# A change to a kernel

A Trainium2 kernel in raw Bass. Each change is traced through the code before it is run; then its result is given, and at the end why.

## The inputs

From the reference program:

~~~python
D_MODEL = 1024
BATCH = 1
SEQ = 256
DEPTH = 2
CTX_LEN = 256
GRID_W = 64
Q_BLOCK = 128
ROPE_THETA = 10000.0
EPS = 1e-6
F_GROUPS = 4
F_GROUP_DIM = 128
F_WIDTH = F_GROUPS * F_GROUP_DIM
MLA_HEADS = 8
MLA_Q_RANK = 256
MLA_KV_RANK = 256
MLA_NOPE_DIM = 64
MLA_ROPE_DIM = 32
MLA_QK_DIM = MLA_NOPE_DIM + MLA_ROPE_DIM
MLA_V_DIM = 64
MLA_WIDTH = MLA_HEADS * MLA_V_DIM
GQA_HEADS = 8
GQA_KV_HEADS = 2
GQA_GROUP = GQA_HEADS // GQA_KV_HEADS
GQA_HEAD_DIM = 64
GQA_WIDTH = GQA_HEADS * GQA_HEAD_DIM
GQA_KV_WIDTH = GQA_KV_HEADS * GQA_HEAD_DIM
N_BRANCHES = 3
D_FF = 4 * D_MODEL
N_MOD = 6
KV_COLS = MLA_KV_RANK + MLA_ROPE_DIM + 2 * GQA_KV_WIDTH
KV_SPLITS = (MLA_KV_RANK, MLA_KV_RANK + MLA_ROPE_DIM, MLA_KV_RANK + MLA_ROPE_DIM + GQA_KV_WIDTH)
REST_SPLITS = (F_WIDTH, F_WIDTH + MLA_Q_RANK, F_WIDTH + MLA_Q_RANK + GQA_WIDTH)
IN_COLS = KV_COLS + F_WIDTH + MLA_Q_RANK + GQA_WIDTH + N_BRANCHES * D_MODEL
D_FF_2 = 2816
NSA_HEADS = 8
NSA_GROUPS = 2
NSA_DH = 64
def setup_inputs(seed=0):
    out = dict(first_inputs(seed))
    for name, value in second_inputs(seed + 1).items():
        if name != "x":
            out[name + "_2"] = value
    return out
def setup_inputs(seed=0):
    import zlib
    import numpy as np
    out = dict(_drawn_inputs(seed))
    spreads = {}
    factors = {'ctx': 6.179,
     'b_ada': 4.541,
     'b_gate': 8.0,
     'mla_q_g': 8.0,
     'mla_kv_g': 8.0,
     'w_uq': 5.197,
     'w_uk': 5.846,
     'gqa_q_g': 8.0,
     'gqa_k_g': 8.0,
     'cmp_pos_k_2': 4.296,
     'gla_a_b_2': 2.969}
    for name, (base, spread) in spreads.items():
        noise = np.random.default_rng([zlib.crc32(name.encode()), seed]).standard_normal(out[name].shape)
        drawn = base * np.exp(spread * noise) if base else spread * noise
        out[name] = __import__('jax').numpy.asarray(drawn.astype(out[name].dtype))
    for name, factor in factors.items():
        out[name] = (out[name] * factor).astype(out[name].dtype)
    return out
~~~

## The kernel

This version passes the check below. Parts that the changes do not touch are left out, as marked.

~~~python
from contextlib import ExitStack, contextmanager
import concourse.bass as bass
from concourse import mybir
F32 = mybir.dt.float32
F32R = mybir.dt.float32r
ALU = mybir.AluOpType
ACT = mybir.ActivationFunctionType
AX = mybir.AxisListType.X
P = 128
D = 1024
KD = D // P
CTX, SEQ = 256, 256
TOK = CTX + SEQ
# ... lines 14 to 17 left out
MODS = 6 * D // P
HEADS, NOPE, ROPE, HD = 8, 64, 32, 64
# ... lines 20 to 22 left out
MLA_SCALE = float(NOPE + ROPE) ** -0.5
GQA_SCALE = float(HD) ** -0.5
FF2 = 2816
FT = FF2 // P
NCMP, CMP_STRIDE, CMP_BLOCK = 15, 16, 32
# ... lines 28 to 35 left out
BANKS = 8
# ... lines 37 to 59 left out
def shape_constants():
# ... lines 61 to 77 left out
    norm = 1.0 / np.sqrt(P * SEQ)
# ... lines 79 to 85 left out
    cols = np.tile(np.arange(grid_w), SEQ // grid_w).astype(np.float32)
# ... lines 87 to 114 left out
class Tally:
# ... lines 116 to 118 left out
        self.bank = 0
    def value(self, name, off=0, div=1):
        v = (self.count.get(name, 0) + off) // div
        for reg, per in self.regs:
            n = per.get(name, 0)
            assert n % div == 0, (name, n)
            if n:
                v = reg * (n // div) + v
        return v
    def next(self, name, n=1):
        self.count[name] = self.count.get(name, 0) + n
        return self.value(name)
    def take(self):
        b = self.bank
        self.bank = (b + 1) % BANKS
        return b, self.next(f"bank{b}")
    def last(self):
        b = (self.bank - 1) % BANKS
        return b, self.value(f"bank{b}")
# ... lines 138 to 142 left out
    def loop(self, reg, times, per):
# ... lines 144 to 148 left out
        before = dict(self.count)
# ... lines 150 to 152 left out
        added = {n: v - before.get(n, 0) for n, v in self.count.items() if v != before.get(n, 0)}
# ... lines 154 to 157 left out
class Chip:
    def __init__(self, nc, ctx):
        def sb(name, n, dtype=F32):
            return ctx.enter_context(nc.sbuf_tensor(name, [P, n], dtype))
        def both(name, n):
            with nc.sbuf_tensor(name, [P, n], F32) as plain:
# ... lines 164 to 169 left out
        self.xT = sb("xT", KD * TOK)[:, :].rearrange("p (k t) -> p k t", k=KD)
        hbuf, hbuf_r = both("hT", 2 * KD * TOK)
        def halves(n):
# ... lines 173 to 175 left out
        self.bias = hbuf[:, at:at + 2 * P * HEADS].rearrange("p (h u) -> p h u", h=HEADS)
# ... lines 177 to 184 left out
        self.mods = sb("mods", LAYERS * 2 * MODS)[:, :].rearrange("p (m s) -> p m s", s=2)
# ... lines 186 to 188 left out
        self.arena, self.arena_r = both("arena", ARENA)
# ... lines 190 to 196 left out
        self.ps = ctx.enter_context(nc.psum_tensor("ps", [P, BANKS, 512], F32))
# ... lines 198 to 201 left out
        self.bank_done = [sem(f"bank_done{b}") for b in range(BANKS)]
        self.bank_read = [sem(f"bank_read{b}") for b in range(BANKS)]
        self.sem = {name: sem(name) for name in (
# ... lines 205 to 211 stand in the diff
            "act2_split", "blocks_split", "small_in", "minus_abs_z", "log1p_ready", "decay_ready", "edecay", "edecay_used", "gla_in",
            "gla_out", "cmp_max", "cmp_exp", "cmp_prob", "nsa_max", "nsa_exp", "nsa_prob", "merge_in",
            "merged")}
    def area(self, at, *dims, rounded=False):
        n = 1
        for d in dims:
            n *= d
        v = (self.arena_r if rounded else self.arena)[:, at:at + n]
        if len(dims) == 1:
            return v
        names = "abcd"[:len(dims)]
        return v.rearrange(f"p ({' '.join(names)}) -> p {' '.join(names)}", **dict(zip(names[1:], dims[1:])))
    def split(self, hi, lo, *dims):
        return self.area(hi, *dims, rounded=True), self.area(lo, *dims, rounded=True)
    def moved(self, result):
        return self.bank_read[result[0]], result[1]
# ... lines 228 to 230 left out
    def vec(self, name, j):
        t, r, _ = VEC[name]
        return self.vecT[:, bass.ds(t * P + r + j, 1)]
def cut(v, *at):
    return v[0][at], v[1][at]
ALL = slice(None)
# ... lines 237 to 243 left out
STD_CKV = 8
FIN_HI, OM_HI, OG_HI, MIXED, TMP_M, GATES = 0, 2048, 4096, 6144, 10240, PROBT
MIXED_HI = 0
SQ, MEAN, STD, PLAIN = 0, 4096, 4608, 5120
HID, HID_HI, HID_SLOTS = 0, 4 * KD * TOK, 4
A2, A2_HI, SILU2, SQ2, STD2, PLAIN2 = 0, 5632, 11264, 12288, 14336, 14592
(QA, KSLC, KWIN, VSLC, VWIN, GA, DCH, KCMP, VCMP, HIDK, ALR, OA, PCT, PROB2, PROBT2, QB, KB, KIN, Z, T1, VB,
 RB, OB) = (0, 1024, 1280, 1536, 1792, 2048, 2096, 2112, 2128, 2256, 2320, 2576, 3600, 4112, 5648,
            7184, 8208, 9232, 10256, 11280, 12304, 14352, 16400)
STATE, SQO = PROB2, KB
OA_HI, OB_HI, MIXED2, MIXED2_HI, MGATE, TMP2 = STATE, STATE + 1024, VB, RB, KB, QB
XN, VN, TABLE, HOT, HOTC = 0, 4096, 4480, 4608, 5120
SH1, SC1, G1, SH2, SC2, G2 = (KD * j for j in range(6))
HALVES = [(0, CTX), (CTX, TOK)]
ADA_FIRST = 8
# ... lines 259 to 268 stand in the diff
    "dve": {**PER_BANK, "dve_step": 63, "h_rounded": 3 * KD, "log1p_ready": 1, "edecay": 3, "cmp_exp": 1,
            "nsa_exp": HEADS},
# ... lines 271 to 274 left out
def build(nc, W, out, scratch, copies):
    with ExitStack() as ctx:
        k = Chip(nc, ctx)
        S, ps, area = k.sem, k.ps, k.area
        ident, ones, pair = k.col("ident"), k.col("ones"), k.col("pair")
# ... lines 280 to 299 left out
        plain = area(PLAIN, KD, TOK)
# ... lines 301 to 318 left out
        act2, act2_split = area(A2, FT, SEQ), k.split(A2_HI, A2, FT, SEQ)
        plain2 = area(PLAIN2, KD, SEQ)
        oa_split, ob_split = k.split(OA_HI, OA, 4, SEQ), k.split(OB_HI, OB, KD, SEQ)
# ... lines 322 to 327 stand in the diff
            return area(HID_HI, HID_SLOTS, TOK if l == 0 else SEQ)[:, j % HID_SLOTS, :]
        def hidden(l):
# ... lines 330 to 332 left out
        def _(sp):
            T = Tally()
            def slot():
                s, _, n = T.panel()
                if not (isinstance(n, int) and n <= SLOTS):
                    sp.wait_ge(k.panel_begun, n - SLOTS + 1)
                return s
            def load(s, parts):
                for j, (dst, src) in enumerate(parts):
                    last = j == len(parts) - 1
                    sp.dma_start(dst, src).then_inc(
# ... lines 344 to 486 left out
            sp.wait_ge(k.bank_read[0], 1)
            sp.dma_start(scratch, k.bias_row).then_inc(S["row_out"], 16)
            sp.wait_ge(S["row_out"], 16)
            sp.dma_start(copies, scratch.unsqueeze(0).broadcast_to([P, HEADS, 512])).then_inc(S["row_copied"], 16)
# ... lines 491 to 493 left out
            for l, first in ((0, ADA_FIRST), (1, 0)):
                times = (MODS // 2 - first) // 4
                with sp.Fori(0, times) as i, T.loop(i, times, {"panel": 4}):
                    for j in range(4):
                        ada(l, (first + j) * 256, i, 1024)
            mix_and_mlp(0)
            project(1)
# ... lines 501 to 507 stand in the diff
                ffn(l, "ffn1")
                second_mixer(l)
                ffn(l, "ffn2")
            sp.wait_ge(S["out_ready"], 4)
            sp.dma_start(out[0].rearrange("(t p) d -> p t d", p=P), area(0, 2, D)).then_inc(S["out_done"], 16)
            sp.wait_ge(S["out_done"], 16)
        @block.tensor
        def _(pe):
            T = Tally()
            def bank():
                b, n = T.take()
                if not (isinstance(n, int) and n == 1):
                    pe.wait_ge(k.bank_read[b], n - 1)
                return b
# ... lines 522 to 529 left out
            def products(o, pairs, start=True, stop=True):
                passes = []
                for a, b in pairs:
                    passes += [(a[0], b[0]), (a[0], b[1]), (a[1], b[0])] if isinstance(a, tuple) else [(a, b)]
                for j, (lhsT, rhs) in enumerate(passes):
                    mm = pe.matmul(o, lhsT, rhs, start=start and j == 0, stop=stop and j == len(passes) - 1,
                                   skip_group_check=True)
                    if fresh[0]:
                        mm.then_inc(k.panel_begun, 1)
                        fresh[0] = False
                return mm
            def result(n, pairs):
                b = bank()
                products(ps[:, b, 0:n], pairs).then_inc(k.bank_done[b], 1)
                return T.last()
# ... lines 545 to 575 left out
            def modulation():
                b = bank()
                for j in range(2):
                    w = view(panel(), 0, KD, 256)
                    mm = products(ps[0:2, b, j * 256:j * 256 + 256], [(cut(k.silu_split, ALL, kt, ALL), cut(w, ALL, kt, ALL))
# ... lines 581 to 583 left out
            def mods_turned(row, group):
                pe.wait_ge(*k.moved(row))
                b = bank()
                for t in range(4):
# ... lines 588 to 599 stand in the diff
                for c in range(2):
                    w = view(panel(), 0, KD, 256)
                    for m in range(2):
                        b = bank()
                        for kt in range(KD):
                            if c == 0 and m == 0:
                                pe.wait_ge(S["h_ready"], T.next("h_ready"))
                            mm = products(ps[:, b, 0:TOK], tile(w, m, h, every)[kt:kt + 1], kt == 0, kt == KD - 1)
# ... lines 608 to 610 left out
                for t in range(4):
                    mm = products(ps[:, b, t * P:t * P + P],
                                  [(cut(h, ALL, kt, slice(t * P, t * P + P)), cut(w, ALL, kt, slice(0, P)))
                                   for kt in range(KD)])
                mm.then_inc(k.bank_done[b], 1)
                result(n, tile(w, 1, h, cols))
# ... lines 617 to 739 left out
            def mix_out(cols):
                n = cols.stop - cols.start
                for j in range(4):
                    w = view(panel(), 0, KD, 256)
                    for m in range(2):
                        b = bank()
                        for kt in range(KD):
                            if j == 0 and m == 0 and kt % 2 == 0:
                                pe.wait_ge(S["mixed_split"], T.next("mixed_split"))
                            mm = products(ps[:, b, 0:n], tile(w, m, mixed_split, cols)[kt:kt + 1], kt == 0, kt == KD - 1)
                        mm.then_inc(k.bank_done[b], 1)
                return T.last()
            def mlp(l, cols):
                n = cols.stop - cols.start
                def up(first=False):
                    for j in range(4):
                        w = view(panel(), 0, KD, 256)
                        for m in range(2):
                            b = bank()
                            for kt in range(KD):
                                if first and j == 0 and m == 0:
                                    pe.wait_ge(S["h_ready"], T.next("h_ready"))
                                mm = products(ps[:, b, 0:n], tile(w, m, k.h, cols)[kt:kt + 1], kt == 0, kt == KD - 1)
                            mm.then_inc(k.bank_done[b], 1)
                up(first=True)
                with pe.Fori(0, 3) as i, T.loop(i, 3, {"panel": 4, "tiles": 8}):
                    up()
                _, hid_lo, hid_hi = hidden(l)
                bs = []
                for kt in range(4 * KD):
                    if kt % 2 == 0:
                        w = view(panel(), 0, 2, D)
                    pe.wait_ge(S["hid_split"], T.next("hid_split"))
                    x = hid_hi[:, kt % HID_SLOTS, :], hid_lo[:, kt, :]
                    for m in range(KD):
                        if kt == 0:
                            bs.append(bank())
                        mm = products(ps[:, bs[m], 0:n], [(cut(w, ALL, kt % 2, slice(m * P, m * P + P)), x)],
                                      kt == 0, kt == 4 * KD - 1)
                        if kt == 4 * KD - 1:
                            mm.then_inc(k.bank_done[bs[m]], 1)
# ... lines 781 to 787 stand in the diff
                before, rows = rows, modulation()
                mods_turned(before, group - 1)
# ... lines 790 to 816 stand in the diff
                        w = view(panel(), 0, KD, 256)
                        for m in range(2):
                            b = bank()
                            for kt in range(KD):
                                if first and x == 0 and m == 0:
                                    pe.wait_ge(S["h_ready"], T.next("h_ready"))
                                mm = products(ps[:, b, 0:SEQ], tile(w, m, h2, ALL)[kt:kt + 1], kt == 0, kt == KD - 1)
                            mm.then_inc(k.bank_done[b], 1)
                pair(first=True)
                with pe.Fori(0, 5) as i, T.loop(i, 5, {"panel": 4, "tiles": 8}):
# ... lines 827 to 829 left out
                for kt in range(FT):
                    if kt % 2 == 0:
                        w = view(panel(), 0, 2, D)
                        pe.wait_ge(S["act2_split"], T.next("act2_split"))
# ... lines 834 to 840 left out
            def wide(panels=2):
# ... lines 842 to 975 left out
            def linear_attention():
# ... lines 977 to 1012 left out
                sq = area(SQO, KD, SEQ)
# ... lines 1014 to 1019 left out
            def merge():
                ready = T.next("merge_in")
# ... lines 1022 to 1066 left out
        def _(act):
# ... lines 1068 to 1073 left out
            def split():
                s, rounds, _ = T.panel()
                act.wait_ge(k.panel_landed[s], rounds * LAND)
                act.activation(k.ring_hi[s][:, :], k.ring[s][:, :], ACT.Copy).then_inc(k.hi_ready[s], 1)
            skip(2)
            act.wait_ge(*k.moved(skip(1)))
            for s, name in enumerate(("c_ctx", "c")):
                t, r, n = VEC[name]
                ins = act.activation(k.silu_c[:, :, s], k.vecT[:, t * P + r:t * P + r + n], ACT.Silu)
            ins.then_inc(S["silu_plain"], 1)
            act.wait_ge(S["silu_plain"], T.next("silu_plain"))
            act.activation(k.silu_split[0], k.silu_c, ACT.Copy).then_inc(S["silu_rounded"], 1)
# ... lines 1086 to 1088 left out
            def modulation(group):
                for _ in range(2):
                    split()
# ... lines 1092 to 1111 stand in the diff
                for m in range(2):
                    b, v = T.take()
                    act.wait_ge(k.bank_done[b], v)
                    act.activation(ckv[:, m, :], ps[:, b, 0:TOK], ACT.Copy).then_inc(k.bank_read[b], 1)
                act.wait_ge(*k.moved(T.last()))
                act.activation(sqk[:, SQ_CKV:SQ_CKV + 2, :], ckv, ACT.Square).then_inc(S["squared_qk"], 1)
                split()
                for x in (kr, kg):
                    b, v = T.take()
                    act.wait_ge(k.bank_done[b], v)
                    act.activation(x, ps[:, b, 0:TOK], ACT.Copy).then_inc(k.bank_read[b], 1)
                act.wait_ge(*k.moved(T.last()))
                act.activation(sqk[:, SQ_KG, :], kg, ACT.Square).then_inc(S["squared_qk"], 1)
# ... lines 1125 to 1127 left out
                act.activation(vg, ps[:, b, :].rearrange("p (t c) -> p t c", t=4),
                               ACT.Copy).then_inc(k.bank_read[b], 1)
# ... lines 1130 to 1196 left out
            def attention(l):
                todo = units(l)
                pv = None
                for u in range(len(todo) + 2):
# ... lines 1201 to 1204 left out
                    if u < len(todo):
# ... lines 1206 to 1210 left out
                        for q, (b, v) in enumerate(tiles):
                            act.wait_ge(k.bank_done[b], v)
                            act.activation(prob[:, buf, q, 0:n], ps[:, b, 0:n], ACT.Exp,
                                           bias=k.stat[:, 8 * buf + q:8 * buf + q + 1],
                                           scale=MLA_SCALE if kind == "m" else GQA_SCALE,
# ... lines 1216 to 1227 left out
            def branches(l, cols, attended):
# ... lines 1229 to 1232 left out
                for c in range(2):
                    for g in range(3):
                        for m in range(4):
# ... lines 1236 to 1241 left out
                            act.activation(gate(m)[:, cols], ps[:, b, 0:n], ACT.Sigmoid,
                                           bias=k.vec("b_gate", (l * 3 + g) * KD + 4 * c + m)).then_inc(k.bank_read[b], 1)
                        split()
                        skip(4)
            def mix_out(cols):
                act.wait_ge(S["gated"], T.next("gated", KD))
                for j in range(4):
                    two = slice(2 * j, 2 * j + 2)
                    act.activation(mixed_split[0][:, two, cols], mixed[:, two, cols], ACT.Copy) \
                        .then_inc(S["mixed_rounded"], 1)
                for j in range(4):
                    split()
                    skip(2)
            def mlp(l, cols):
                hid, _, hid_hi = hidden(l)
                def up():
                    for j in range(4):
                        split()
                        for m in range(2):
                            used = (T.bank + BANKS - HID_SLOTS) % BANKS
                            act.wait_ge(k.bank_read[used], T.value(f"bank{used}"))
                            b, v = T.take()
                            act.wait_ge(k.bank_done[b], v)
                            act.activation(relu(l, 2 * j + m), ps[:, b, 0:TOK if l == 0 else SEQ], ACT.Relu) \
                                .then_inc(S["relu_ready"], 1)
# ... lines 1267 to 1281 stand in the diff
                if group >= 1:
                    skip(1)
# ... lines 1284 to 1290 stand in the diff
                heads(cols)
# ... lines 1292 to 1302 stand in the diff
                b, v = T.take()
                act.wait_ge(k.bank_done[b], v)
                act.activation(area(STD2, SEQ), ps[:, b, 0:SEQ],
                               ACT.Sqrt, scale=1.0 / D, bias=eps).then_inc(k.bank_read[b], 1)
                if halved:
                    for kt in range(KD):
                        act.wait_ge(S["h_plain"], T.next("h_plain"))
                        act.activation(k.h2[0][:, kt, :], plain2[:, kt, :], ACT.Copy).then_inc(S["h_rounded"], 1)
# ... lines 1311 to 1321 left out
                with act.Fori(0, 5) as i, T.loop(i, 5, {"panel": 4, "tiles": 8}):
# ... lines 1323 to 1426 left out
            def sparse_attention():
# ... lines 1428 to 1431 left out
                for u in range(HEADS + 2):
                    if u < HEADS:
# ... lines 1434 to 1436 left out
                        for j in range(4):
# ... lines 1438 to 1440 left out
                            ins = act.activation(p, p, ACT.Exp, bias=k.stat[:, 16 * buf + j:16 * buf + j + 1],
# ... lines 1442 to 1456 left out
            def linear_attention():
# ... lines 1458 to 1470 left out
                for hp in range(2):
                    b, v = T.take()
                    act.wait_ge(k.bank_done[b], v)
                    act.activation(t1[:, 2 * hp:2 * hp + 2, :], ps[:, b, :].rearrange("p (h c) -> p h c", h=2),
                                   ACT.Sqrt, scale=1.0 / DV, bias=eps).then_inc(k.bank_read[b], 1)
            def merge():
# ... lines 1477 to 1488 left out
                        split()
                        skip(2)
# ... lines 1491 to 1512 stand in the diff
                for g in range(2):
                    b, v = T.take()
                    act.wait_ge(k.bank_done[b], v)
                    act.activation(outT[:, t, g * 512:g * 512 + 512], ps[:, b, :], ACT.Copy) \
                        .then_inc(S["out_ready"], 1)
        @block.vector
        def _(dve):
# ... lines 1520 to 1524 left out
            def over(v, dims):
                return v.broadcast_to(dims)
# ... lines 1527 to 1533 left out
           "p (q n h) -> p q h n", q=2, n=NCMP)) \
# ... lines 1535 to 1537 left out
            for t, r in enumerate(VEC_ROWS):
                ins = dve.tensor_copy(k.vecT[:, t * P:t * P + r], ps[:, b, t * P:t * P + r])
            ins.then_inc(k.bank_read[b], 1)
            for kt in range(KD):
                b, v = T.take()
                dve.wait_ge(k.bank_done[b], v)
                dve.tensor_copy(k.xT[:, kt, :], ps[:, b, :]).then_inc(k.bank_read[b], 1)
            dve.wait_ge(*k.moved(T.last()))
            dve.wait_ge(S["silu_rounded"], T.next("silu_rounded"))
            dve.tensor_tensor(k.silu_split[1], k.silu_c, k.silu_split[0], ALU.subtract).then_inc(S["silu_split"], 1)
            def modulation(group):
                t, r, _ = VEC["b_ada"]
                four = slice(4 * group, 4 * group + 4)
                b, v = T.take()
                dve.wait_ge(k.bank_done[b], v)
                bias = k.vecT[:, t * P + r + four.start:t * P + r + four.stop]
                dve.tensor_tensor(k.mods[:, four, :], ps[:, b, 0:8].rearrange("p (m s) -> p m s", s=2),
                                  over(bias.unsqueeze(2), [P, 4, 2]), ALU.add).then_inc(k.bank_read[b], 1)
            def scales(rows):
                dve.wait_ge(*k.moved(T.last()))
                for sc in rows:
                    ins = dve.tensor_scalar(k.mods[:, sc:sc + KD, :], k.mods[:, sc:sc + KD, :], 1.0, None, ALU.add)
                ins.then_inc(S["dve_step"], 1)
                dve.wait_ge(S["dve_step"], T.next("dve_step"))
# ... lines 1562 to 1600 stand in the diff
                    if u < todo:
                        b, v = T.take()
# ... lines 1603 to 1607 left out
            def qk_norm(l, cols):
                every = slice(0, TOK)
                for x, std, name, col, tiles, cs in (
                        (ckv, STD_CKV, "mla_kv_g", 2 * l, 2, every), (kg.unsqueeze(1), SQ_KG, "gqa_k_g", l, 1, every),
                        (cq, SQ_CQ, "mla_q_g", 2 * l, 2, cols)):
                    dve.wait_ge(*k.moved(skip(1)))
                    r = sqk[:, std, cs]
                    dve.reciprocal(r, r).then_inc(S["dve_step"], 1)
                    dve.wait_ge(S["dve_step"], T.next("dve_step"))
                    for j in range(tiles):
                        ins = dve.scalar_tensor_tensor(x[:, j, cs], x[:, j, cs], k.vec(name, col + j), r,
                                                       ALU.mult, ALU.mult)
                    ins.then_inc(S["normed"], 1)
# ... lines 1621 to 1629 left out
                ins = dve.scalar_tensor_tensor(x, x, k.vec("gqa_q_g", l), r, ALU.mult, ALU.mult)
                ins.then_inc(S["normed"], 1)
                dve.wait_ge(S["normed"], T.next("normed", 4))
            def rope():
                skip(4 + 4 + 4 + 2)
                todo = rotated
                for j, (name, x) in enumerate(todo):
# ... lines 1637 to 1641 left out
                    ins = dve.tensor_tensor(x[:, CTX:TOK], x[:, CTX:TOK], cos, ALU.mult)
                ins.then_inc(S["dve_step"], 1)
                dve.wait_ge(S["dve_step"], T.next("dve_step"))
                for j, (name, x) in enumerate(todo):
                    ins = dve.tensor_tensor(x[:, CTX:TOK], x[:, CTX:TOK], area(ROT + j * SEQ, SEQ), ALU.add)
                ins.then_inc(S["roped"], 1)
            def attention(l):
                todo = units(l)
                score, out_of = {}, {}
                def moved(u):
                    kind, half, c, a = todo[u]
                    b, n = out_of[u // 2]
                    dve.wait_ge(k.bank_done[b], n)
                    o = om if kind == "m" else og
                    dve.tensor_copy(o[:, c, slice(*HALVES[half])], ps[:, b, 0:SEQ]).then_inc(k.bank_read[b], 1)
                for u in range(len(todo) + 2):
# ... lines 1658 to 1667 left out
                    if 1 <= u <= len(todo):
# ... lines 1669 to 1673 left out
                        for q in range(2):
                            p = prob[:, buf, q, 0:n]
                            ins = dve.tensor_scalar(p, p, rsum[:, q:q + 1], None, ALU.mult)
                        ins.then_inc(S["prob_ready"], 1)
                        skip(2)
                    if u < len(todo):
                        buf, n = u % 2, HALVES[todo[u][1]][1]
                        nmax = k.stat[:, 8 * buf:8 * buf + 2]
                        for q, (b, v) in enumerate(score[u]):
                            dve.wait_ge(k.bank_done[b], v)
                            ins = dve.tensor_reduce(nmax[:, q:q + 1], ps[:, b, 0:n], AX, ALU.max, negate=True)
                        ins.then_inc(S["dve_step"], 1)
                        dve.wait_ge(S["dve_step"], T.next("dve_step"))
                        scale = MLA_SCALE if todo[u][0] == "m" else GQA_SCALE
# ... lines 1688 to 1691 left out
            def branches(cols):
# ... lines 1693 to 1715 left out
                for j in range(4):
                    two = slice(2 * j, 2 * j + 2)
                    dve.wait_ge(S["mixed_rounded"], T.next("mixed_rounded"))
                    dve.tensor_tensor(mixed_split[1][:, two, cols], mixed[:, two, cols], mixed_split[0][:, two, cols],
                                      ALU.subtract).then_inc(S["mixed_split"], 1)
            def residual(tile, b, cols, halves, g):
                for s in halves:
                    c0, c1 = HALVES[s]
                    x = k.xT[:, tile, c0:c1]
                    ins = dve.scalar_tensor_tensor(x, ps[:, b, c0 - cols.start:c1 - cols.start],
                                                   k.mods[:, g + tile, s:s + 1], x, ALU.mult, ALU.add)
                return ins
# ... lines 1728 to 1732 left out
            scales((SC1,))
            for l in range(LAYERS):
                cols = slice(0 if l == 0 else CTX, TOK)
# ... lines 1736 to 1742 stand in the diff
                rope()
                attention(l)
                branches(cols)
                for m in range(KD):
                    b, v = T.take()
# ... lines 1748 to 1755 stand in the diff
                hid, hid_lo, hid_hi = hidden(l)
                def squared(j, o):
                    b, v = T.take()
                    dve.wait_ge(S["relu_ready"], T.next("relu_ready"))
                    dve.tensor_tensor(o, relu(l, j), ps[:, b, 0:n], ALU.mult).then_inc(k.bank_read[b], 1)
                for j in range(8):
                    squared(j, hid[:, j, :])
                with dve.Fori(0, 3) as i, T.loop(i, 3, {"tiles": 8, "relu_ready": 8}):
                    for j in range(8):
                        squared(j, hid[:, bass.ds(i * 8 + (8 + j), 1), :].rearrange("p o n -> p (o n)"))
                for kt in range(4 * KD):
                    dve.wait_ge(S["hid_rounded"], T.next("hid_rounded"))
                    dve.tensor_tensor(hid_lo[:, kt, :], hid[:, kt, :], hid_hi[:, kt % HID_SLOTS, :], ALU.subtract) \
                        .then_inc(S["hid_split"], 1)
                for m in range(KD):
                    b, v = T.take()
# ... lines 1772 to 1778 stand in the diff
            dve.wait_ge(S["dve_step"], T.next("dve_step"))
            dve.memset(chain.rearrange("p (n i) -> p n i", i=CHUNK)[:, :, 0:1], 0.0).then_inc(S["dve_step"], 1)
            dve.wait_ge(S["dve_step"], T.next("dve_step"))
            dve.wait_ge(S["bias_in"], 16)
            def rms(name, l):
                std = area(STD2, SEQ)
                dve.wait_ge(*k.moved(skip(1)))
                dve.reciprocal(std, std).then_inc(S["dve_step"], 1)
                dve.wait_ge(S["dve_step"], T.next("dve_step"))
                if l is None:
                    for kt in range(KD):
                        ins = dve.scalar_tensor_tensor(plain2[:, kt, :], y[:, kt, :], k.vec(name, kt), std, ALU.mult, ALU.mult)
                    ins.then_inc(S["final_ready"], 1)
                    return
                for kt in range(KD + 2):
                    if kt < KD:
                        dve.scalar_tensor_tensor(plain2[:, kt, :], y[:, kt, :], k.vec(name, l * KD + kt), std,
                                                 ALU.mult, ALU.mult).then_inc(S["h_plain"], 1)
                    if kt >= 2:
                        dve.wait_ge(S["h_rounded"], T.next("h_rounded"))
# ... lines 1799 to 1801 left out
                dve.tensor_scalar(hi, x, 1.0, None, ALU.mult).then_inc(S["dve_step"], 1)
# ... lines 1803 to 1825 left out
            def in_projections(l):
                skip(4)
                for x, name in enumerate(("cmp_pos_k_2", "cmp_pos_v_2")):
                    t, r, _ = VEC[name]
                    for g in range(2):
                        b, v = T.take()
                        dve.wait_ge(k.bank_done[b], v)
                        for half in range(2):
                            at = slice(HD * half, HD * half + HD)
                            src = ps[at, b, 0:SEQ].rearrange("p (n j e) -> p e j n", j=JP // 2, e=2)
                            for s in range(2):
                                pos = k.vecT[at, bass.ds(l * JP + (t * P + r + s * JP // 2), JP // 2)]
                                ins = dve.tensor_tensor(
# ... lines 1839 to 1853 left out
                dve.scalar_tensor_tensor(z, z, 0.0, t1, ALU.min, ALU.subtract).then_inc(S["dve_step"], 1)
# ... lines 1855 to 1863 left out
                dve.tensor_tensor(kin, kb, z, ALU.mult).then_inc(S["dve_step"], 1)
# ... lines 1865 to 1871 left out
            def sparse_attention():
# ... lines 1873 to 1882 left out
                wide = [P, 2, HEADS, NCMP]
                dve.tensor_reduce(st, pc, AX, ALU.max).then_inc(S["dve_step"], 1)
# ... lines 1885 to 1888 left out
                dve.tensor_reduce(st, pc, AX, ALU.add).then_inc(S["dve_step"], 1)
# ... lines 1890 to 1892 left out
                dve.tensor_tensor(st, st, heads3[:, :, :, 0], ALU.mult).then_inc(S["dve_step"], 1)
# ... lines 1894 to 1897 left out
                dve.tensor_tensor(pc, pc, over(st.unsqueeze(3), wide), ALU.mult).then_inc(S["cmp_prob"], 1)
                out_of = {}
                def moved(u):
                    b, n = out_of[u // 2]
                    dve.wait_ge(k.bank_done[b], n)
                    dve.tensor_copy(oa[:, u // 2, :], ps[:, b, 0:SEQ]).then_inc(k.bank_read[b], 1)
                for u in range(HEADS + 2):
# ... lines 1905 to 1908 left out
                    if 1 <= u <= HEADS:
# ... lines 1910 to 1916 left out
                        dve.tensor_tensor(two, two, heads3[:, :, h, 1:3], ALU.mult).then_inc(S["dve_step"], 1)
                        dve.wait_ge(S["dve_step"], T.next("dve_step"))
                        for j in range(4):
# ... lines 1920 to 1922 left out
                            ins = dve.tensor_scalar(p, p, sums[:, j:j + 1], None, ALU.mult)
# ... lines 1924 to 2006 left out
                        dve.tensor_tensor(m, m, tmp, ALU.add).then_inc(S["dve_step"], 1)
# ... lines 2008 to 2048 left out
~~~

## The check

Each version is built for the chip and then run in the instruction-level simulator with its race detector on. The run must end, and the outputs must be finite and agree with the reference within bounds. A version can fail by a data race, a semaphore race, a deadlock, NaN or inf, wrong values, a read of memory that it has not written, or a refusal by the build. The simulator fills memory that was never written with NaN and refuses most reads of bytes that still belong to an earlier tile.

## Change 1, to the kernel above

~~~diff
--- before.py
+++ after.py
@@ -205,7 +205,7 @@
             "act_step", "dve_step",
             "const_in", "vec_in", "tok_in", "table_in", "neg_row", "silu_plain", "silu_rounded", "silu_split", "row_out",
             "row_copied", "bias_in", "final_ready", "out_ready", "out_done",
-            "x_ready", "y_ready", "centred", "squared", "h_plain", "h_rounded", "h_ready",
+            "x_ready", "y_ready", "centred", "squared", "scaled", "h_plain", "h_rounded", "h_ready",
             "mods_ready", "squared_qk", "normed", "latent_rounded", "latent_split", "roped", "row_max", "prob_ready",
             "branch_rounded", "branch_split", "gated", "mixed_rounded", "mixed_split", "relu_ready", "hid_rounded", "hid_split",
             "hid_used",
@@ -259,10 +259,9 @@
 ADA = LAYERS * MODS // 2
 PANELS_1, PANELS_2 = 176, 108
 N_VEC = len(VEC) + 2
-LAST_DOWN = 2
 PER_BANK = {f"bank{b}": 31 for b in range(BANKS)}
 PER_LAYER = {
-    "pe": {**PER_BANK, "panel": PANELS_2, "squared": 3, "h_ready": 3 * KD, "act2_split": FT, "small_in": 48, "blocks_split": 2, "cmp_prob": 1,
+    "pe": {**PER_BANK, "panel": PANELS_2, "squared": 3 * KD, "h_ready": 3 * KD, "act2_split": FT, "small_in": 48, "blocks_split": 2, "cmp_prob": 1,
            "nsa_prob": HEADS, "gla_in": 1, "gla_out": 1, "merge_in": 1, "merged": 4},
     "act": {**PER_BANK, "panel": PANELS_2, "act_step": 1, "h_plain": 3 * KD, "minus_abs_z": 1, "decay_ready": 2,
             "edecay_used": 1, "cmp_max": 1, "nsa_max": HEADS},
@@ -322,6 +321,9 @@
         mixed2, mixed2_split = area(MIXED2, KD, SEQ), k.split(MIXED2_HI, MIXED2, KD, SEQ)
         rotated = ([("rot32", kr), ("rot64", kg)] + [("rot32", qr[:, j, :]) for j in range(2)]
                    + [("rot64", qg[:, c, :]) for c in range(4)])
+        def modulated(sc, sh, halves):
+            return lambda kt: [(slice(*HALVES[s]), k.mods[:, sc + kt, s:s + 1], k.mods[:, sh + kt, s:s + 1])
+                               for s in halves]
         def gate(m):
             return area(GATES + m * TOK, TOK)
         def relu(l, j):
@@ -501,7 +503,7 @@
             mix_and_mlp(1)
             assert T.count["panel"] == PANELS_1, T.count["panel"]
             sp.wait_ge(S["row_copied"], 16)
-            sp.wait_ge(S["y_ready"], 1)
+            sp.wait_ge(S["y_ready"], KD)
             sp.dma_start(k.bias, bass.AP(copies.tensor, P - 1, [[512 * HEADS - 1, P], [512, HEADS], [1, 2 * P]])) \
                 .then_inc(S["bias_in"], 16)
             with sp.Fori(0, LAYERS) as l, T.loop(l, LAYERS, {"panel": PANELS_2}):
@@ -588,12 +590,24 @@
                     mm = pe.transpose(ps[:, b, 2 * t:2 * t + 2], k.mod_rows[group % 2][:, t * P:t * P + P],
                                       ident[0:2, 0:2])
                 mm.then_inc(k.bank_done[b], 1)
-            def norm(cols):
+            def last_results():
+                return [((T.bank + kt) % BANKS, T.value(f"bank{(T.bank + kt) % BANKS}")) for kt in range(KD)]
+            def norm(cols, added):
                 n = cols.stop - cols.start
-                result(n, [(ones, k.xT[:, kt, cols]) for kt in range(KD)])
-                pe.wait_ge(S["squared"], T.next("squared"))
+                b = bank()
+                for kt in range(KD):
+                    if added:
+                        pe.wait_ge(*k.moved(added[kt]))
+                    else:
+                        pe.wait_ge(S["x_ready"], T.next("x_ready"))
+                    mm = products(ps[:, b, 0:n], [(ones, k.xT[:, kt, cols])], kt == 0, kt == KD - 1)
+                mm.then_inc(k.bank_done[b], 1)
                 sq = area(SQ, KD, TOK)
-                result(n, [(ones, sq[:, kt, cols]) for kt in range(KD)])
+                b = bank()
+                for kt in range(KD):
+                    pe.wait_ge(S["squared"], T.next("squared"))
+                    mm = products(ps[:, b, 0:n], [(ones, sq[:, kt, cols])], kt == 0, kt == KD - 1)
+                mm.then_inc(k.bank_done[b], 1)
             def project(cols):
                 n = cols.stop - cols.start
                 h, every = k.h, slice(0, TOK)
@@ -781,7 +795,7 @@
                     if kt < 4 * KD - HID_SLOTS:
                         mm.then_inc(S["hid_used"], 1)
                 return T.last()
-            x_moved = T.last()
+            x_moved = last_results()
             pe.wait_ge(S["silu_split"], T.next("silu_split"))
             rows = modulation()
             for group in range(1, ADA_FIRST // 2):
@@ -790,27 +804,25 @@
             mods_turned(rows, group)
             for l in range(LAYERS):
                 cols = slice(0 if l == 0 else CTX, TOK)
-                if l == 0:
-                    pe.wait_ge(*k.moved(x_moved))
-                else:
-                    pe.wait_ge(S["x_ready"], T.next("x_ready"))
-                norm(slice(0, TOK))
+                norm(slice(0, TOK), x_moved if l == 0 else None)
                 fourier(l, project(cols))
                 qk_norm(cols)
                 rope(heads(cols))
                 attention(l)
                 branches(cols)
-                pe.wait_ge(*k.moved(mix_out(cols)))
-                norm(cols)
-                pe.wait_ge(S["x_ready"], T.next("x_ready"))
-                norm(cols)
-                pe.wait_ge(*k.moved(mlp(l, cols)))
-                norm(cols)
+                mix_out(cols)
+                norm(cols, last_results())
+                norm(cols, None)
+                mlp(l, cols)
+                norm(cols, last_results())
             h2 = k.h2
             def rms():
-                pe.wait_ge(S["squared"], T.next("squared"))
                 sq = area(SQ2, KD, SEQ)
-                result(SEQ, [(ones, sq[:, kt, :]) for kt in range(KD)])
+                b = bank()
+                for kt in range(KD):
+                    pe.wait_ge(S["squared"], T.next("squared"))
+                    mm = products(ps[:, b, 0:SEQ], [(ones, sq[:, kt, :])], kt == 0, kt == KD - 1)
+                mm.then_inc(k.bank_done[b], 1)
             def ffn():
                 def pair(first=False):
                     for x in range(2):
@@ -1092,20 +1104,29 @@
                 b, v = T.take()
                 act.wait_ge(k.bank_done[b], v)
                 act.activation(k.mod_rows[group % 2], ps[0:2, b, :], ACT.Copy).then_inc(k.bank_read[b], 1)
-            def norm(centred, cols, halved=False):
+            def norm(centred, cols, affine=None):
                 n = cols.stop - cols.start
                 skip(1)
-                act.wait_ge(S["centred"], T.next("centred"))
-                act.activation(area(SQ, KD, TOK)[:, :, cols], centred[:, :, cols], ACT.Square) \
-                    .then_inc(S["squared"], 1)
+                for kt in range(KD):
+                    act.wait_ge(S["centred"], T.next("centred"))
+                    act.activation(area(SQ, KD, TOK)[:, kt, cols], centred[:, kt, cols], ACT.Square) \
+                        .then_inc(S["squared"], 1)
                 b, v = T.take()
                 act.wait_ge(k.bank_done[b], v)
                 act.activation(area(STD, TOK)[:, cols], ps[:, b, 0:n],
                                ACT.Sqrt, scale=1.0 / D, bias=eps).then_inc(k.bank_read[b], 1)
-                if halved:
-                    for kt in range(KD):
-                        act.wait_ge(S["h_plain"], T.next("h_plain"))
-                        act.activation(k.h[0][:, kt, cols], centred[:, kt, cols], ACT.Copy).then_inc(S["h_rounded"], 1)
+                if affine:
+                    for kt in range(KD + 1):
+                        if kt < KD:
+                            act.wait_ge(S["scaled"], T.next("scaled"))
+                            for part, scale, shift in affine(kt):
+                                ins = act.activation(centred[:, kt, part], centred[:, kt, part], ACT.Identity,
+                                                     scale=scale, bias=shift)
+                            ins.then_inc(S["h_plain"], 1)
+                        if kt >= 1:
+                            act.wait_ge(S["h_plain"], T.next("h_plain"))
+                            act.activation(k.h[0][:, kt - 1, cols], centred[:, kt - 1, cols], ACT.Copy) \
+                                .then_inc(S["h_rounded"], 1)
             def project(cols):
                 n = cols.stop - cols.start
                 split()
@@ -1267,15 +1288,13 @@
                 up()
                 with act.Fori(0, 3) as i, T.loop(i, 3, {"panel": 4, "tiles": 8}):
                     up()
-                last = T.last()
+                act.wait_ge(*k.moved(T.last()))
                 for kt in range(4 * KD):
-                    if kt % 2 == 0 and (l == 0 or kt < 4 * KD - 4):
-                        split()
-                    if kt == 0:
-                        act.wait_ge(*k.moved(last))
                     if kt >= HID_SLOTS:
                         act.wait_ge(S["hid_used"], T.next("hid_used"))
                     act.activation(hid_hi[:, kt % HID_SLOTS, :], hid[:, kt, :], ACT.Copy).then_inc(S["hid_rounded"], 1)
+                    if kt % 2 == 1 and (l == 0 or kt < 4 * KD - 4):
+                        split()
                 skip(KD)
             for group in range(ADA_FIRST // 2):
                 modulation(group)
@@ -1284,7 +1303,8 @@
             skip(1)
             for l in range(LAYERS):
                 cols = slice(0 if l == 0 else CTX, TOK)
-                norm(plain, slice(0, TOK), halved=True)
+                halves, mod = (0, 1) if l == 0 else (1,), l * MODS
+                norm(plain, slice(0, TOK), modulated(mod + SC1, mod + SH1, (0, 1)))
                 project(cols)
                 fourier(l)
                 qk_norm(cols)
@@ -1292,11 +1312,14 @@
                 branches(l, cols, attention(l))
                 mix_out(cols)
                 norm(k.xT, cols)
-                norm(plain, cols, halved=True)
+                norm(plain, cols, modulated(mod + SC2, mod + SH2, halves))
                 mlp(l, cols)
                 norm(k.xT, cols)
             def rms(halved=True, split_first=False):
-                act.activation(area(SQ2, KD, SEQ), y, ACT.Square).then_inc(S["squared"], 1)
+                for kt in range(KD):
+                    b = (T.bank + kt) % BANKS
+                    act.wait_ge(k.bank_read[b], T.value(f"bank{b}"))
+                    act.activation(area(SQ2, KD, SEQ)[:, kt, :], y[:, kt, :], ACT.Square).then_inc(S["squared"], 1)
                 if split_first:
                     split()
                     split()
@@ -1491,22 +1514,17 @@
                 for _ in range(4):
                     split()
                     skip(2)
-            act.wait_ge(S["y_ready"], T.next("y_ready"))
+            act.wait_ge(S["y_ready"], T.next("y_ready", KD))
             with act.Fori(0, LAYERS) as l, T.loop(l, LAYERS, PER_LAYER["act"]):
-                act.wait_ge(k.bank_read[LAST_DOWN], T.value(f"bank{LAST_DOWN}"))
                 rms(split_first=True)
                 ffn(ahead=True)
-                act.wait_ge(*k.moved(T.last()))
                 rms()
                 in_projections()
                 sparse_attention()
                 linear_attention()
                 merge()
-                act.wait_ge(*k.moved(T.last()))
                 rms()
                 ffn(ahead=False)
-                assert T.last()[0] == LAST_DOWN, T.last()
-            act.wait_ge(*k.moved(T.last()))
             rms(halved=False)
             outT = area(0, 2, D)
             for t in range(2):
@@ -1562,39 +1580,32 @@
             def norm(dst, cols, affine, ready):
                 n = cols.stop - cols.start
                 mean, std = area(MEAN, TOK)[:, cols], area(STD, TOK)[:, cols]
-                wide = [P, KD, n]
                 b, v = T.take()
                 dve.wait_ge(k.bank_done[b], v)
                 dve.tensor_scalar(mean, ps[:, b, 0:n], 1.0 / D, None, ALU.mult).then_inc(k.bank_read[b], 1)
                 dve.wait_ge(*k.moved(T.last()))
-                d = dst[:, :, cols]
-                dve.tensor_tensor(d, k.xT[:, :, cols], over(mean.unsqueeze(1), wide), ALU.subtract) \
-                    .then_inc(S["centred"], 1)
+                for kt in range(KD):
+                    dve.tensor_tensor(dst[:, kt, cols], k.xT[:, kt, cols], mean, ALU.subtract).then_inc(S["centred"], 1)
                 dve.wait_ge(*k.moved(skip(1)))
                 dve.reciprocal(std, std).then_inc(S["dve_step"], 1)
                 dve.wait_ge(S["dve_step"], T.next("dve_step"))
-                dve.tensor_tensor(d, d, over(std.unsqueeze(1), wide), ALU.mult).then_inc(S["dve_step"], 1)
-                dve.wait_ge(S["dve_step"], T.next("dve_step"))
                 for kt in range(KD + 2):
+                    d = dst[:, kt % KD, cols]
                     if kt < KD:
-                        for part, scale, shift in affine(kt):
-                            o = dst[:, kt, part]
-                            ins = dve.tensor_scalar(o, o, scale, shift, ALU.mult, ALU.add)
-                        if ready == "h_ready":
-                            ins.then_inc(S["h_plain"], 1)
-                        elif kt == KD - 1:
-                            ins.then_inc(S[ready], 1)
-                    if kt >= 2 and ready == "h_ready":
+                        dve.tensor_tensor(d, d, std, ALU.mult).then_inc(S["scaled" if affine is None else "dve_step"], 1)
+                    if affine is None and kt >= 2:
                         dve.wait_ge(S["h_rounded"], T.next("h_rounded"))
                         dve.tensor_tensor(k.h[1][:, kt - 2, cols], dst[:, kt - 2, cols], k.h[0][:, kt - 2, cols],
                                           ALU.subtract).then_inc(S["h_ready"], 1)
-                if ready != "h_ready":
-                    dve.wait_ge(S[ready], T.next(ready))
-            def modulated(sc, sh, halves):
-                return lambda kt: [(slice(*HALVES[s]), k.mods[:, sc + kt, s:s + 1], k.mods[:, sh + kt, s:s + 1])
-                                   for s in halves]
-            def gained(name, l, cols):
-                return lambda kt: [(cols, k.vec(f"{name}_g", l * KD + kt), k.vec(f"{name}_b", l * KD + kt))]
+                    if affine is not None and 1 <= kt <= KD:
+                        dve.wait_ge(S["dve_step"], T.next("dve_step"))
+                        gain, bias = affine(kt - 1)
+                        o = dst[:, kt - 1, cols]
+                        dve.tensor_scalar(o, o, gain, bias, ALU.mult, ALU.add).then_inc(S[ready], 1)
+                if affine is not None:
+                    dve.wait_ge(S[ready], T.next(ready, KD))
+            def gained(name, l):
+                return lambda kt: (k.vec(f"{name}_g", l * KD + kt), k.vec(f"{name}_b", l * KD + kt))
             def fourier(l):
                 todo = 8 if l == 0 else 4
                 for u in range(todo + 1):
@@ -1736,7 +1747,7 @@
                 n = cols.stop - cols.start
                 halves = (0, 1) if l == 0 else (1,)
                 mod = l * MODS
-                norm(plain, slice(0, TOK), modulated(mod + SC1, mod + SH1, (0, 1)), "h_ready")
+                norm(plain, slice(0, TOK), None, "h_ready")
                 skip(4 + 1 + 2 + 4 + 4)
                 fourier(l)
                 qk_norm(l, cols)
@@ -1748,8 +1759,8 @@
                     dve.wait_ge(k.bank_done[b], v)
                     residual(m, b, cols, halves, mod + G1).then_inc(k.bank_read[b], 1)
                 dve.wait_ge(*k.moved(T.last()))
-                norm(k.xT, cols, gained("ln1", l, cols), "x_ready")
-                norm(plain, cols, modulated(mod + SC2, mod + SH2, halves), "h_ready")
+                norm(k.xT, cols, gained("ln1", l), "x_ready")
+                norm(plain, cols, None, "h_ready")
                 x = k.xT[:, :, cols]
                 dve.tensor_scalar(x, x, ALPHA, None, ALU.mult).then_inc(S["dve_step"], 1)
                 dve.wait_ge(S["dve_step"], T.next("dve_step"))
@@ -1772,7 +1783,7 @@
                     dve.wait_ge(k.bank_done[b], v)
                     residual(m, b, cols, halves, mod + G2).then_inc(k.bank_read[b], 1)
                 dve.wait_ge(*k.moved(T.last()))
-                norm(k.xT, cols, gained("ln2", l, cols), "x_ready" if l == 0 else "y_ready")
+                norm(k.xT, cols, gained("ln2", l), "x_ready" if l == 0 else "y_ready")
             dve.memset(chain, 1.0)
             dve.memset(k.p_cmp, 0.0)
             dve.memset(k.hid_v, 0.0).then_inc(S["dve_step"], 1)
~~~

### Trace

1. The diff, hunk by hunk.
   - Semaphore list: adds `scaled`.
   - `PER_LAYER["pe"]["squared"]` goes from 3 to 3*KD = 24, and `LAST_DOWN` goes.
   - `modulated` moves to the shared scope.
   - SP waits `y_ready` for KD.
   - PE `norm`: one wait per tile, on `bank_read` or `x_ready`, then one `squared` wait per tile. `last_results` is new.
   - PE main: `x_moved` becomes a list and the whole-result waits go. PE `rms` waits `squared` per tile.
   - ACT `norm`: Square per tile; Identity with `mods` scale and bias, in place on `plain`; Copy one tile behind.
   - ACT `mlp`: the split moves to after odd `kt`.
   - ACT main: `rms` squares per tile after `bank_read[b]`; three `k.moved(T.last())` waits and the `LAST_DOWN` wait go.
   - DVE `norm`: per-tile centring, scaling, gain and bias; its callers follow.

2. PE `last_results`. Does `(T.bank + kt) % BANKS` name tile kt? `mix_out` takes 4*2 = 8 banks, `mlp` takes 8 in `bs`, and the start of DVE copies `k.xT[:, kt, :]` from 8 takes. After 8 takes the bank pointer is at the oldest, which is tile 0, and `T.value` is that bank's take count. The argument is evaluated before `b = bank()` inside `norm`. DVE's `residual(m, ...).then_inc(k.bank_read[b], 1)` posts after tile m of `xT` is written. Closed for first, middle and last tile.

3. `x_ready` and `y_ready`. DVE posts 8 per gained norm: ln1 l0, ln2 l0 and ln1 l1 on `x_ready`, ln2 l1 on `y_ready`. PE waits 8 in the second norm of l0 and in the first and second norms of l1, with values 1..24. SP and ACT wait `y_ready` for 8. Counts agree.

4. DVE `norm`, RAW on `d`. Is `d*std` issued before the centred write has landed? DVE first waits the bank of ACT's Sqrt, which follows the PE product, which follows all 8 `squared`, each behind one `centred`. All 8 writes and ACT's reads are done. For gained norms, kt=1 issues multiply 1 and then waits `dve_step` for multiply 0. At kt=8 there is no multiply, only the wait for multiply 7 and then tile 7's gain and bias. At kt=9 nothing is issued. That is 8 increments and 8 waits; closed by `dve.wait_ge(S["dve_step"], T.next("dve_step"))`.

5. The `scaled` handshake. ACT kt=0: wait `scaled` 1, Identity 0. kt=1: Identity 1, wait `h_plain` 1, Copy 0, `h_rounded` 1. DVE kt=2 has already posted `scaled` 3 when it waits `h_rounded` 1, so there is no cycle. Last trip: ACT kt=8 copies tile 7, and DVE kt=9 subtracts tile 7. Identity's write is ordered before Copy by `h_plain`, and before DVE's subtraction by `h_rounded`.
   `h_plain` is posted by ACT here and by DVE in the later `rms`. Every ACT post is waited by ACT inside `norm`, and DVE's posts follow a Sqrt that ACT issues afterwards, so the two do not mix.

6. New operands: `k.mods[:, sc + kt, s:s + 1]` is [P, 1]. The Trainium skill's ScalarE page lets scale and bias be per-partition pointer operands. DVE writes `mods`, and `scales` waits for its own step before later work. ACT's read comes behind a later DVE `scaled`. The point where SC2 is prepared is in lines left out; DVE itself read the same columns at that point before the change.

7. ACT `mlp` order. PE's kt=0 needs panel 0, split after Copy 1. ACT's kt=4 waits `hid_used` 1, from PE's kt=0. By then two panels are split and `hid_split` can reach 4. The wait on the last up tile needs only PE and DVE. For l=1 the splits are kt=1,3,..27 = 14, as before with 0,2,..26. No cycle comes from the new position.

8. `squared` counts in the layer loop. ACT posts 8 in each of three `rms` calls, and PE waits 8 in each: 24 per layer, which matches `3 * KD`. The bank count is 31*8 = 248 takes per iteration, a multiple of 8, so the bank indices are the same in every iteration.

9. ACT `rms` data. Does `bank_read[b]` at the current count imply y tile kt? After `merge` ACT's closing loop is 4 times `split(); skip(2)`, 8 takes, so bank T.bank+0 is the oldest of those eight results. The DVE lines that finish y after `merge` are left out; one read per bank is what the counts need.

10. ACT `rms` destination. What else did the removed `act.wait_ge(*k.moved(T.last()))` before the second-mixer `rms` calls protect? It held ACT until the last of eight results had been read, hence until PE had finished all eight groups. Now Square 0 needs only the first result read. Square writes `area(SQ2, KD, SEQ)`, words 12288..14336, tile kt at 12288+256*kt.
    - After an ffn, PE reads `act2_split`: lo 0..5632, hi 5632..11264. No overlap with SQ2.
    - After `merge`, the output product's operand is declared as `mixed2_split = k.split(MIXED2_HI, MIXED2, KD, SEQ)` with `MIXED2, MIXED2_HI = VB, RB`. Lo is at VB = 12304..14352, hi at RB = 14352..16400.
    Lo overlaps SQ2 in 12304..14336, nearly the whole square buffer.

11. Run of the `merge` to `rms` passage. Each panel carries two output tiles, and each tile contracts over 8 kt; a split product uses `(a[0], b[1])`, the lo operand, for every kt. PE finishes tile 0, DVE reads it and posts `bank_read`. ACT, its four splits issued, passes the wait for kt=0 and writes 12288..12544. That hits lo tile 0 at 12304..12560, which PE still reads at kt=0 for tiles 1..7. Tile 1's Square covers 12544..12800 while tiles 2..7 are owed, and so on up to tile 6.

12. Does something else hold ACT? `split()` waits for panel data, and the last split serves only tiles 6 and 7. It can finish before PE starts them, and no wait on their completion comes before Square 0. PE's `squared` waits come after its merge products in PE order, which holds PE, not ACT. The architecture page of the Trainium skill says that engines are independent and synchronise only through semaphores. Nothing printed orders PE's later reads before ACT's writes. The PE merge lines are left out, but the declared operand and the eight closing takes fix the shape.

13. First-mixer counterpart: `MIXED_HI = 0` overlaps `SQ` = 0, but ACT's Square there waits `centred`, and DVE centres only after `dve.wait_ge(*k.moved(T.last()))`, the last result. That one closes.

14. Weighing. Handshakes, counts and operands of the first mixer close. The remaining fault is the square buffer of the `rms` after `merge`, written over the lo half of `mixed2` while output products still read it. The accesses are unordered, so the race detector should report them before any value comparison. The residual doubt is the unseen merge code.

Verdict before the run: it fails with a data race (chance of passing: 10 in 100).

### Result

The version failed with a data race.

~~~text
RaceCondition: Single-core race (core 0)
WRITE(arena) without proper synchronization with prior op READ(arena_r) which is PE instruction #12120, but this WRITE is only synchronized with PE instructions through #12071.
Prior Instruction I-13437 :  PE Matmult out=[dt.float32@ps_set+2048:[[4096, 128], [1, 256]]] in=[dt.float32r@arena_r_set+12304:[[18944, 128], [1, 256]], dt.float32r@ring2_hi_set:[[2048, 128], [1, 128]]] start_tensor_calc=False stop_tensor_calc=False tile_size=(128, 128) tile_position=(0, 0) 
Current Instruction I-16847 : ACT Activation wait:S[bank_read6]>=R[Activation_tmp_16844] out=[dt.float32@arena_set+12288:[[18944, 128], [1, 256]]] in=[dt.float32@xT_set+256:[[4096, 128], [1, 256]], 0, 1, 0] func=ActivationFunctionType.Square  update:S[squared]++1
~~~

## Trying a fix

Steps 10 to 12 found this fault. `bank_read6` is tile 0's wait; Square writes `arena` from 12288, while PE #12120, a tile 6 product into bank 4 (`ps` offset 2048), reads lo from 12304. The repair must hold Square until the last output result is read.

~~~diff
--- before.py
+++ after.py
@@ -1524,4 +1524,5 @@
                 linear_attention()
                 merge()
+                act.wait_ge(*k.moved(T.last()))
                 rms()
                 ffn(ahead=False)
~~~

The last result's `bank_read` follows its last product, and PE completes products in order, so every read of `mixed2_split` precedes Square 0. ACT has issued all four splits by then, so no cycle arises, and no count or buffer changes. After the ffn calls, `act2_split` ends at 11264, below 12288, so those passages keep their waits per tile. A later fault in the second iteration or the closing norm remains possible but looks unlikely. Chance of passing: 90 in 100.

The patched version passed the check.

The pass confirms that the wait after `merge()` closes the race; the patched version was not run on a chip. It cures the fault. The try's "must hold Square until the last output result is read" is too strict: Square has to wait only for the last product that reads the lo half, which that product's `bank_done` already shows, and only while `SQ2` keeps its place. That the output products are issued in tile order and read `mixed2_split` rests on left-out lines of PE's `merge`. Given up is the per-tile overlap of this one `rms`, whose `bank_read` waits are now redundant if DVE reads the results in tile order, in lines left out.

## Why change 1 failed

The deciding rule, from the Trainium skill's architecture page and the message: engines are ordered only by semaphores. A wait for one tile's result says nothing of later products that read the same operand. Before the change, `act.wait_ge(*k.moved(T.last()))` after `merge()` protected the lo half of `mixed2`. On a chip, Square could overwrite operands still to be read: harm, not run.

The trace in hindsight. The verdict before the run was right. Steps 10 to 12 decided it. Step 11's "PE still reads at kt=0 for tiles 1..7" is too wide: the message has ACT ordered through #12071, which fits the first matmul of tile 4, leaving the rest of tile 4 and tiles 5 to 7. Its "tiles 2..7 are owed" for tile 1's Square is too wide in the same way. Step 10's "needs only the first result read" and step 12's "Nothing printed orders PE's later reads" omit the same link: `split` waits `panel_landed`, and SP's `slot` waits `panel_begun`. Step 12's conclusion holds for the reads left open.

Step 12's "the last split serves only tiles 6 and 7" is likely false, and step 7's "PE's kt=0 needs panel 0, split after Copy 1" is false: for l=1 PE takes 16 down panels and ACT splits only 14 in that loop, so ACT already runs two panels ahead there. After `merge` a lead fits #12071 too, of two panels if there are four slots (`SLOTS` is left out): `ring2` means at least three slots, and with those the split of tile 6's own panel could not order ACT as far as tile 4. Step 7's finding of no cycle stands.

Step 3's "second norm" is the third `norm` call of each layer in PE; its counts hold. Steps 6, 9, 11 and 12 leaned on left-out lines; the message's address, bank and weight slice fit the assumed merge operand, and the patched version's pass supports the rest under the simulator.

To carry over. When one wait for the last result is split into per-tile waits, check what else the old wait protected: compare the destination's address range with every operand that the remaining products on the other engine still read. An overlap is a fault only where no semaphore orders those reads before the write.
